# A change to a kernel

A Trainium2 kernel in Tile. Each change is traced through the code before it is run; then its result is given, and at the end why.

## The inputs

From the reference program:

~~~python
D_MODEL = 1024
BATCH = 1
SEQ = 1024
DEPTH = 1
HD = 64
QBLK = 128
A_GROUPS = 3
A_HEADS = 8
A_PATTERNS = ((128, 1), (512, 4), (2048, 16))
A_QKV_W = A_GROUPS * A_HEADS * HD
BRANCH_W = A_HEADS * HD
B_HEADS = 8
B_KV = 2
NSA_CMP_BLK = 32
NSA_CMP_STRIDE = 16
NSA_CMP_HIDDEN = 256
NSA_SEL_BLK = 64
NSA_N_SEL = 16
NSA_WINDOW = 512
C_HEADS = 8
C_KV = 2
C_WINDOW = 128
N_BRANCH = 3
DEEPNORM_ALPHA = (2 * DEPTH) ** 0.25
DEEPNORM_BETA = (8 * DEPTH) ** -0.25
LN_EPS = 1e-5
NEG = -1e30
FORCE_SCORE = 1e4
ATTN_SCALE = HD ** -0.5
IN_WIDTHS = (A_QKV_W, A_QKV_W, A_QKV_W, BRANCH_W,
             B_HEADS * HD, B_KV * HD, B_KV * HD, B_KV * HD, B_KV * HD, B_KV * HD, B_KV * HD,
             BRANCH_W, B_HEADS * 3,
             C_HEADS * HD, C_KV * HD, C_KV * HD, BRANCH_W,
             N_BRANCH * D_MODEL)
IN_COLS = sum(IN_WIDTHS)
kernel_name = "hybrid_dilated_nsa_swa_gated_deepnorm"
_drawn_inputs = setup_inputs
def setup_inputs(seed: int = 0) -> dict:
    key = jax.random.key(seed)
    ks = jax.random.split(key, 11)
    x = jax.random.normal(ks[0], (BATCH, SEQ, D_MODEL), jnp.float32)
    w_in = jax.random.normal(ks[1], (DEPTH, D_MODEL, IN_COLS), jnp.float32) * D_MODEL ** -0.5
    b_in = 0.02 * jax.random.normal(ks[2], (DEPTH, IN_COLS), jnp.float32)
    w_cmp1 = jax.random.normal(ks[3], (DEPTH, 2, NSA_CMP_BLK * HD, NSA_CMP_HIDDEN), jnp.float32) * (NSA_CMP_BLK * HD) ** -0.5
    w_cmp2 = jax.random.normal(ks[4], (DEPTH, 2, NSA_CMP_HIDDEN, HD), jnp.float32) * NSA_CMP_HIDDEN ** -0.5
    cmp_pos = 0.02 * jax.random.normal(ks[5], (DEPTH, 2, NSA_CMP_BLK, HD), jnp.float32)
    sinks = 0.5 * jax.random.normal(ks[6], (DEPTH, C_HEADS), jnp.float32)
    w_branch = jax.random.normal(ks[7], (DEPTH, N_BRANCH, BRANCH_W, D_MODEL), jnp.float32) * (BRANCH_W ** -0.5 * DEEPNORM_BETA)
    w_out = jax.random.normal(ks[8], (DEPTH, D_MODEL, D_MODEL), jnp.float32) * (D_MODEL ** -0.5 * DEEPNORM_BETA)
    ln_g = 1.0 + 0.02 * jax.random.normal(ks[9], (DEPTH, D_MODEL), jnp.float32)
    ln_b = 0.02 * jax.random.normal(ks[10], (DEPTH, D_MODEL), jnp.float32)
    return {"x": x, "w_in": w_in, "b_in": b_in, "w_cmp1": w_cmp1, "w_cmp2": w_cmp2,
            "cmp_pos": cmp_pos, "sinks": sinks, "w_branch": w_branch, "w_out": w_out,
            "ln_g": ln_g, "ln_b": ln_b}
def setup_inputs(seed=0):
    import zlib
    import numpy as np
    out = dict(_drawn_inputs(seed))
    spreads = {}
    factors = {'b_in': 8.0, 'cmp_pos': 64.0, 'sinks': 23.617, 'ln_g': 8.107, 'ln_b': 8.315}
    for name, (base, spread) in spreads.items():
        noise = np.random.default_rng([zlib.crc32(name.encode()), seed]).standard_normal(out[name].shape)
        drawn = base * np.exp(spread * noise) if base else spread * noise
        out[name] = __import__('jax').numpy.asarray(drawn.astype(out[name].dtype))
    for name, factor in factors.items():
        out[name] = (out[name] * factor).astype(out[name].dtype)
    return out
~~~

## The kernel

This version passes the check below. Parts that the changes do not touch are left out, as marked.

~~~python
from contextlib import ExitStack
import numpy as np
import concourse.bass as bass
import concourse.tile as tile
from concourse import mybir
from concourse._compat import with_exitstack
F32 = mybir.dt.float32
F32R = mybir.dt.float32r
AF = mybir.ActivationFunctionType
OP = mybir.AluOpType
PSUM = bass.MemoryType.PSUM
P = 128
S = 1024
D = 1024
KT = 8
NB = 8
BIG = 1.0e30
# ... lines 18 to 20 left out
SEL_W, CMP_W = 1024, 120
TILES = {}
# ... lines 23 to 31 left out
    TILES[_x] = _n
# ... lines 33 to 35 left out
        TILES[_x, _p] = _n
# ... lines 37 to 41 left out
NT = _n
# ... lines 43 to 46 left out
    at = dict(zip(names, np.concatenate([[0], np.cumsum(w)[:-1]])))
    cols = np.zeros((NT, P), np.int64)
    i = np.arange(P)
    for key, n in TILES.items():
        if isinstance(key, str):
            cols[n] = at[key] + i
        elif key[0] in ("aq", "ak", "av"):
# ... lines 54 to 61 left out
def _constants():
# ... lines 63 to 66 left out
    sel = np.where(d >= 0, d, BIG).astype(f)
    v = np.arange(P)[None, :]
    far = np.where(v > p, p + 512 - v, BIG).astype(f)
    u = np.arange(CMP_W)[None, :]
    d = p - 16 * (u - 56) - 31
    cmp_ = np.where(d >= 0, d, BIG).astype(f)
    i, r = p % 32, p // 32
    v = np.arange(256)[None, :]
    d = i + 224 - v
    g1 = np.where((d >= 0) & (d <= 128), 4 * d, BIG).astype(f)
    g2 = np.where((d >= 0) & (d <= 512) & (d % 4 == 0), 4 * d, BIG).astype(f)
    d = 4 * i + r + 128 - v
    g0 = np.where((d >= 0) & (d <= 128), d, BIG).astype(f)
    d = p + 128 - v
# ... lines 81 to 88 stand in the diff
B_STRIP = SEL_W + P + CMP_W
TAP = None
# ... lines 91 to 94 left out
def trunk(ctx: ExitStack, tc: tile.TileContext, xt, x, w, wg, bt, bg, w1, w2, pos, sinks, wbr, wout,
          lng, lnb, const, out):
    nc = tc.nc
# ... lines 98 to 199 stand in the diff
            st = ap.tile([P, B_STRIP], F32, tag="strip", name=f"ast{p}{s}")
# ... lines 201 to 207 stand in the diff
        (q0, k0, v0), (q1, k1, v1), (q2, k2, v2) = t[0], t[1], t[2]
        v1, v2 = [v.rearrange("p (r c) d -> p r c d", r=4) for v in (v1, v2)]
# ... lines 210 to 216 stand in the diff
                wid = 32 * (b + 1)
                n0 = 256 if b else 128
                npad = nch * P
# ... lines 220 to 236 stand in the diff
                                     k0[hs, (b + 1) * P - n0:(b + 1) * P], start=True, stop=True)
                    e2 = e[:, :2 * npad].rearrange("p (g c) -> p g c", g=2)
                    if wid < npad:
                        nc.gpsimd.memset(e2[:, :, wid:], BIG)
                    st = strips[s]
                    st2 = st[:, :512].rearrange("p (g c) -> p g c", g=2)
# ... lines 243 to 247 left out
                    nc.vector.tensor_tensor_reduce(
                        e[:, 2 * npad:tot], ps0[:, s, :n0], st[:, 768 - n0:768], 1.0, mn[:, s:s + 1],
                        OP.add, OP.min, mn[:, s:s + 1])
                    nc.scalar.activation(e, e, AF.Exp, bias=mn[:, s:s + 1], scale=-1.0,
# ... lines 252 to 254 left out
                pt0 = []
                for s in range(2):
# ... lines 257 to 264 stand in the diff
                        nc.tensor.transpose(tq[:, j], e[:, (n1 + j) * P:(n1 + j + 1) * P], ident)
                    evac_copy(pts[s][:, bl], tp[:, :n1])
                    z = ap.tile([P, 2, P], F32, tag="pt0", name="apt0", bufs=3)
                    pt0.append(z)
                    evac_copy(z[:, :n0 // P], tq[:, :n0 // P])
# ... lines 270 to 275 left out
            for r in range(4):
                for i, v in enumerate((v1, v2)):
                    for c in range(nch):
                        for s in range(2):
                            nc.tensor.matmul(
                                pvn[64 * s:64 * s + 64, r], v[:, r, c, 64 * s:64 * s + 64],
                                pts[s][:, :, i * nch + c, 32 * r:32 * r + 32], start=False,
                                stop=(r == 3 and i == 1 and c == nch - 1), skip_group_check=True)
            nc.vector.tensor_copy(
                y[:, gb * 512:(gb + 1) * 512].rearrange("p (b i r) -> p b r i", b=4, r=4),
                pvn.rearrange("p r b i -> p b r i"))
# ... lines 287 to 347 stand in the diff
            for j in range(4):
                pp = 4 * c + j
                st = ap.tile([P, 2, 63], F32, tag="cst", name="cst")
                nc.vector.tensor_scalar(
                    st, k2[:, :, pp:pp + 8 * 62 + 1:8], pt[:, pp:pp + 1], None, op0=OP.add)
                nc.tensor.matmul(ph, st.rearrange("p a b -> p (a b)"), wc[:, j], start=(pp == 0), stop=(pp == 15))
        x1 = ap.tile([126, 256], F32, tag="tmp", name="cx", bufs=3)
        nc.scalar.copy(x1, ph)
        x2 = ap.tile([126, 256], F32, tag="tmp", name="cx2", bufs=3)
        nc.vector.tensor_mul(x2, x1, x1)
        nc.vector.tensor_scalar(x2, x2, 0.044715, 1.0, op0=OP.mult, op1=OP.add)
        nc.vector.tensor_mul(x2, x2, x1)
# ... lines 360 to 366 stand in the diff
        nc.vector.tensor_copy(hT, tp)
        wt = ap.tile([P, 2, 64], F32, tag="cw2", name="cw2")
        load(wt, w2[which])
# ... lines 370 to 376 stand in the diff
                                 start=(c == 0), stop=(c == 1), skip_group_check=True)
        t = ap.tile([P, 64], F32, tag="kc", name="kct", bufs=4)
        nc.vector.memset(t, 0.0)
# ... lines 380 to 390 stand in the diff
                                 start=(c == 0 and s == 0), stop=(c == 1), skip_group_check=True)
# ... lines 392 to 425 stand in the diff
        for b in range(NB):
            nsel = (b + 1) * P
            near = min(b + 1, 4) * P
            far = P if b >= 4 else 0
            tot = near + far + 64
            pts = []
            for s in range(2):
                st = strips[s]
# ... lines 434 to 437 left out
                mn = ap.tile([P, 3], F32, tag="mn", name="bmn", bufs=4)
                den = ap.tile([P, 3], F32, tag="den", name="bden", bufs=4)
# ... lines 440 to 455 stand in the diff
                                                   OP.add, OP.min, mn[:, 1:2])
                scores(ps[:, P:P + 64], qs, kc, s, b, slice(0, 64))
                co = 1152 + 56 - 8 * b
                nc.vector.tensor_tensor_reduce(e2[:, near + far:], ps[:, P:P + 64], st[:, co:co + 64], 1.0, INIT,
                                               OP.add, OP.min, mn[:, 2:3])
                parts = ((e2[:, near + far:], 2, 0), (e1[:, :], 0, 1), (e2[:, :near + far], 1, 2))
# ... lines 462 to 465 left out
                nc.vector.tensor_mul(rc, rc, gts[:, b, 3 * h:3 * h + 3])
                for e, i, g in parts:
                    nc.vector.tensor_scalar(e, e, rc[:, g:g + 1], None, op0=OP.mult)
                units = [(e1, j, P) for j in range(b + 1)] + [(e2, j, P) for j in range((near + far) // P)]
                units += [(e2, (near + far) // P, 64)]
# ... lines 471 to 477 stand in the diff
                    if nf:
                        evac_copy(pt[:, u0:u0 + nf], tp[:, :nf])
                    if nf < len(us):
# ... lines 481 to 487 stand in the diff
            for j, v in enumerate(vs):
                for s in range(2):
                    nc.tensor.matmul(pv[64 * s:64 * s + 64, b % 4], v[:, 64 * s:64 * s + 64], pts[s][:, j],
                                     start=(j == 0), stop=False, skip_group_check=True)
            for s in range(2):
                nc.tensor.matmul(pv[64 * s:64 * s + 64, b % 4], vc[:, s], pts[s][:63, len(vs)],
                                 start=False, stop=True, skip_group_check=True)
            if b % 4 == 3:
                nc.vector.tensor_copy(y[:, (b - 3) * P:(b + 1) * P], pv.rearrange("p a b -> p (a b)"))
        tap(f"yb{p}", y)
        store_y(("b", p), y)
    def c_attention(p, qs, ks, v):
# ... lines 500 to 506 stand in the diff
            n = 256 if b else 128
# ... lines 508 to 514 stand in the diff
                e = ap.tile([P, 257], F32, tag="e", name="ce", bufs=3)
                rows.append(e)
                scores(ps[:, s, :n], qs, ks, s, b, slice((b + 1) * P - n, (b + 1) * P))
                nc.vector.tensor_tensor_reduce(e[:, :n], ps[:, s, :n], strips[s][:, 256 - n:256], 1.0,
                                               nsink[:, h:h + 1], OP.add, OP.min, mn[:, s:s + 1])
                nc.vector.tensor_copy(e[:, n:n + 1], nsink[:, h:h + 1])
                nc.scalar.activation(e[:, :n + 1], e[:, :n + 1], AF.Exp, bias=mn[:, s:s + 1], scale=-1.0,
# ... lines 522 to 528 stand in the diff
                for j in range(nk):
                    nc.tensor.transpose(tp[:, s, j], e[:, j * P:(j + 1) * P], ident)
# ... lines 531 to 537 stand in the diff
                                     pt[:, s, j], start=(j == 0), stop=(j == nk - 1), skip_group_check=True)
            if b % 4 == 3:
# ... lines 540 to 606 stand in the diff
                if ib == 2:
                    nc.scalar.copy(mhl[d][0][:, c], mm[:, c])
                    nc.gpsimd.tensor_sub(mhl[d][1][:, c], mm[:, c], mhl[d][0][:, c].bitcast(F32))
# ... lines 610 to 619 stand in the diff
    gb = gslot("lng")
    load(gb, lng.to_broadcast([P, D]))
    bb = gslot("lnb")
    load(bb, lnb.to_broadcast([P, D]))
    for b in range(NB):
        c = slice(b * P, (b + 1) * P)
        xr = gslot(f"xres{b}")
        load(xr, x[c, :])
# ... lines 628 to 634 stand in the diff
                nc.tensor.matmul(ps, mh[:, c], lo[:, ch], start=False, stop=False)
                nc.tensor.matmul(ps, ml[:, c], hi[:, ch], start=False, stop=(k == KT - 1))
            nc.vector.scalar_tensor_tensor(xr[:, ch], xr[:, ch], ALPHA, ps, op0=OP.mult, op1=OP.add,
                                           accum_out=sm[:, h:h + 1])
        mu = ep.tile([P, 4], F32, tag="mu", name="mu")
        nc.vector.tensor_add(mu[:, 0:1], sm[:, 0:1], sm[:, 1:2])
        nc.vector.tensor_scalar(mu[:, 1:2], mu[:, 0:1], -1.0 / D, None, op0=OP.mult)
        sq = gslot(f"sq{b}")
        nc.scalar.activation(sq, xr, AF.Square, bias=mu[:, 1:2], scale=1.0, accum_out=mu[:, 2:3])
        v_ = ep.tile([P, 4], F32, tag="vv", name="vv")
# ... lines 645 to 664 left out
def layout(inputs):
    g = {k: np.asarray(v) for k, v in inputs.items()}
    x = np.ascontiguousarray(g["x"][0])
    cols, gate = _columns()
    w_in, b_in = g["w_in"][0], g["b_in"][0]
    perm = np.concatenate([np.where(np.arange(P) < 64, 64 * p + np.arange(P), 64 * (p + 3) + np.arange(P))
                           for p in range(4)])
    wbr = np.stack([g["w_branch"][0, 0], g["w_branch"][0, 1][perm], g["w_branch"][0, 2][perm]])
    a = {
# ... lines 674 to 682 stand in the diff
        "sinks": g["sinks"].reshape(1, 8),
        "wbr": np.ascontiguousarray(wbr.reshape(3, 4, P, 8, P).transpose(0, 3, 2, 1, 4)).reshape(3, 8, P, 512),
        "wout": np.ascontiguousarray(g["w_out"][0].reshape(KT, P, D)),
        "lng": g["ln_g"].reshape(1, D),
        "lnb": g["ln_b"].reshape(1, D),
        "const": _constants(),
# ... lines 689 to 696 left out
~~~

## The check

Each version is built for the chip and then run in the instruction-level simulator with its race detector on. The run must end, and the outputs must be finite and agree with the reference within bounds. A version can fail by a data race, a semaphore race, a deadlock, NaN or inf, wrong values, a read of memory that it has not written, or a refusal by the build. The simulator fills memory that was never written with NaN and refuses most reads of bytes that still belong to an earlier tile. Tile gives a tile its slot at its first write; tiles of one tag take their slots in the order in which the code first writes them, while other ready work may be reordered; a deadlock over slots is found when the kernel is built.

## Change 1, to the kernel above

~~~diff
--- before.py
+++ after.py
@@ -81,8 +81,9 @@
     c = np.where((d >= 0) & (d <= 127), d, BIG).astype(f)
     ident = np.eye(P, dtype=f)
     rows = (p >= 31).astype(f)
-    return np.concatenate([ident, rows, sel, far, cmp_, g1, g2, g0, c], axis=1)
-C_ID, C_ROW, C_SEL = 0, 128, 129
+    summ = ((np.arange(P)[:, None] % 32) == np.arange(24)[None, :]).astype(f)
+    return np.concatenate([ident, rows, summ, sel, far, cmp_, g1, g2, g0, c], axis=1)
+C_ID, C_ROW, C_SUM, C_SEL = 0, 128, 129, 153
 C_A = C_SEL + SEL_W + P + CMP_W
 C_C = C_A + 768
 C_ALL = C_C + 256
@@ -98,102 +99,205 @@
     a_slope = [float(2.0 ** (-8.0 * (i + 1) / 24)) for i in range(24)]
     b_slope = [float(2.0 ** -(i + 1)) for i in range(8)]
     cpool = ctx.enter_context(tc.tile_pool(name="cpool", bufs=1))
-    wpool = ctx.enter_context(tc.tile_pool(name="wpool", bufs=2))
-    psum = ctx.enter_context(tc.tile_pool(name="psum", bufs=2, space=PSUM))
+    psum = ctx.enter_context(tc.tile_pool(name="psum", bufs=8, space=PSUM))
     dram = ctx.enter_context(tc.tile_pool(name="dram", bufs=1, space=bass.MemoryType.DRAM))
-    con = cpool.tile([P, C_ALL], F32, name="con")
-    ident = con[:, C_ID:C_ID + P]
+    ident = cpool.tile([P, P], F32, name="ident")
     btile = cpool.tile([P, NT], F32, name="btile")
-    btq = cpool.tile([P, NT], F32, name="btq")
-    bth = cpool.tile([P, NT], F32, name="bth")
-    xh = [cpool.tile([P, S], F32R, tag=f"xh{k}", name=f"xh{k}") for k in range(KT)]
-    xl = [cpool.tile([P, S], F32R, tag=f"xl{k}", name=f"xl{k}") for k in range(KT)]
     sink = cpool.tile([P, 8], F32, name="sink")
     nsink = cpool.tile([P, 8], F32, name="nsink")
+    gts = cpool.tile([P, 8, 24], F32, name="gts")
+    rowm = cpool.tile([P, 1], F32, name="rowm")
     ydram = {}
-    engs = [nc.sync]
-    def load(dst, src, e=0):
-        engs[e % len(engs)].dma_start(out=dst, in_=src)
-    def load_x(k):
-        raw = wpool.tile([P, S], F32, tag="raw", name=f"xr{k}", bufs=3)
-        load(raw, xt[k])
-        nc.scalar.copy(xh[k], raw)
-        nc.vector.tensor_sub(xl[k], raw, xh[k].bitcast(F32))
-    def weights(src, n, name, q=1024):
-        raw = wpool.tile([P, q], F32, tag="raw", name=f"wr_{name}", bufs=3)
-        hi = wpool.tile([P, q], F32R, tag="whi", name=f"wh_{name}")
-        lo = wpool.tile([P, q], F32R, tag="wlo", name=f"wl_{name}")
-        load(raw, src)
-        nc.scalar.copy(hi, raw)
-        nc.gpsimd.tensor_sub(lo, raw, hi.bitcast(F32))
-        return hi, lo
-    def product(ps, hi, lo, mh, ml, m=P, nk=KT):
-        for k in range(nk):
-            h, l = hi[:, k * m:(k + 1) * m], lo[:, k * m:(k + 1) * m]
-            nc.tensor.matmul(ps, h, mh[k], start=(k == 0), stop=False)
-            nc.tensor.matmul(ps, h, ml[k], start=False, stop=False)
-            nc.tensor.matmul(ps, l, mh[k], start=False, stop=(k == nk - 1))
-    def halves(ts, h):
-        return [t[:, h * 512:(h + 1) * 512] for t in ts]
-    def dense(key, evac):
-        n = TILES[key]
-        hi, lo = weights(w[n], n, f"d{n}")
-        for h in range(2):
-            ps = psum.tile([P, 512], F32, tag="dn", name=f"dn{n}_{h}")
-            product(ps, hi, lo, halves(xh, h), halves(xl, h))
-            evac(h, ps)
-        return n
-    def scaled(o, ps, n, eng=None):
-        nc.scalar.activation(o, ps, AF.Identity, bias=btq[:, n:n + 1], scale=-0.125)
-    def biased(o, ps, n):
-        nc.scalar.activation(o, ps, AF.Identity, bias=btile[:, n:n + 1], scale=1.0)
+    hdram = {}
+    def load(dst, src):
+        nc.sync.dma_start(out=dst, in_=src)
+    def store(dst, src):
+        nc.sync.dma_start(out=dst, in_=src)
     cnt = {"ev": 0}
     def evac_copy(o, i):
         cnt["ev"] += 1
-        if cnt["ev"] % 2:
+        if cnt["ev"] % 3:
             nc.scalar.copy(o, i)
         else:
             nc.vector.tensor_copy(o, i)
-    att = tc.tile_pool(name="att", bufs=2)
-    ap = att.__enter__()
-    def slot(name, dt=F32, shape=(P, 1024)):
-        return ap.tile(list(shape), dt, tag="g", name=name, bufs=11)
+    def mm3(ps, hi, lo, mh, ml, first, last):
+        n = len(mh)
+        for k in range(n):
+            h, l = hi[:, k * P:(k + 1) * P], lo[:, k * P:(k + 1) * P]
+            nc.tensor.matmul(ps, h, mh[k], start=(first and k == 0), stop=False, skip_group_check=True)
+            nc.tensor.matmul(ps, h, ml[k], start=False, stop=False, skip_group_check=True)
+            nc.tensor.matmul(ps, l, mh[k], start=False, stop=(last and k == n - 1), skip_group_check=True)
+    XOPS = ("b11", "b21", "t2", "t1", "b22", "t3", "t4")
+    dpool = tc.tile_pool(name="dpool", bufs=2)
+    dp = dpool.__enter__()
+    xh = {o: [dp.tile([P, 512], F32R, name=f"xh_{o}{j}", bufs=1) for j in range(4)] for o in XOPS}
+    xl = {o: [dp.tile([P, 512], F32R, name=f"xl_{o}{j}", bufs=1) for j in range(4)] for o in XOPS}
+    wgt = dp.tile([P, KT, 32], F32, tag="raw", name="wgt", bufs=2)
+    load(wgt, wg)
+    gsum = [psum.tile([P, 512], F32, tag="ps", name=f"gs{h}") for h in range(2)]
+    for j in range(4):
+        r1 = dp.tile([P, S], F32, tag="out", name=f"xr1{j}", bufs=4)
+        r2 = dp.tile([P, S], F32, tag="out", name=f"xr2{j}", bufs=4)
+        load(r1, xt[j])
+        load(r2, xt[4 + j])
+        for k, r in ((j, r1), (4 + j, r2)):
+            for h in range(2):
+                g = k % 4
+                nc.tensor.matmul(gsum[h][32 * g:32 * g + 32], wgt[:, k], r[:, h * 512:(h + 1) * 512],
+                                 start=(k < 4), stop=(k >= 4), skip_group_check=True, tile_position=(0, 32 * g))
+        v = {"b11": r1[:, :512], "b21": r2[:, :512], "b22": r2[:, 512:]}
+        b12 = r1[:, 512:]
+        for o in ("t1", "t2", "t3", "t4"):
+            v[o] = dp.tile([P, 512], F32, tag="st", name=f"x{o}{j}", bufs=4)
+        def xsplit(o, j=j, v=v):
+            nc.scalar.copy(xh[o][j], v[o])
+            nc.vector.tensor_sub(xl[o][j], v[o], xh[o][j].bitcast(F32))
+        xsplit("b11")
+        nc.gpsimd.tensor_sub(v["t1"], b12, v["b11"])
+        nc.gpsimd.tensor_sub(v["t2"], v["b22"], v["t1"])
+        xsplit("t2")
+        xsplit("t1")
+        xsplit("b21")
+        nc.gpsimd.tensor_sub(v["t3"], v["b22"], b12)
+        nc.gpsimd.tensor_sub(v["t4"], v["b21"], v["t2"])
+        xsplit("t3")
+        xsplit("b22")
+        xsplit("t4")
+    load(btile, bt)
+    def small_setup():
+        load(ident, const[:, C_ID:C_ID + P])
+        load(rowm, const[:, C_ROW:C_ROW + 1])
+        load(sink, sinks.to_broadcast([P, 8]))
+        nc.vector.tensor_scalar(nsink, sink, -1.0, None, op0=OP.mult)
+    def gates_b():
+        selm = dp.tile([P, 24], F32, tag="sel", name="selm", bufs=1)
+        load(selm, const[:, C_SUM:C_SUM + 24])
+        bgb = dp.tile([P, 24], F32, tag="sel2", name="bgb", bufs=1)
+        load(bgb, bg.to_broadcast([P, 24]))
+        gx = dp.tile([P, S], F32, tag="out", name="gx", bufs=4)
+        for h in range(2):
+            nc.scalar.copy(gx[:, h * 512:(h + 1) * 512], gsum[h])
+        gp = psum.tile([P, 8, 24], F32, tag="ps", name="gp")
+        for b in range(8):
+            nc.tensor.matmul(gp[:, b], gx[:, b * P:(b + 1) * P], selm, start=(b == 0), stop=(b == 7),
+                             skip_group_check=True)
+        nc.vector.tensor_tensor(gts, gp, bgb[:, None, :].to_broadcast([P, 8, 24]), op=OP.add)
+        nc.scalar.activation(gts, gts, AF.Tanh, scale=0.5)
+        nc.vector.tensor_scalar(gts, gts, 0.5, 0.5, op0=OP.mult, op1=OP.add)
+        nc.vector.tensor_scalar(gts[:, 0, 0:24:3], gts[:, 0, 0:24:3], rowm, None, op0=OP.mult)
+    def dense_pair(k1, k2):
+        n1, n2 = TILES[k1], TILES[k2]
+        raw = dp.tile([P, 2, 1024], F32, tag="raw", name=f"w{n1}", bufs=2)
+        load(raw[:, 0], w[n1])
+        load(raw[:, 1], w[n2])
+        if k1[0] in ("aq", "bq", "cq"):
+            nc.vector.tensor_scalar(raw, raw, -0.125, None, op0=OP.mult)
+            b1, b2 = btq[:, n1:n1 + 1], btq[:, n2:n2 + 1]
+        else:
+            b1, b2 = btile[:, n1:n1 + 1], btile[:, n2:n2 + 1]
+        v = {"a11": raw[:, 0, :512], "a12": raw[:, 0, 512:], "a22": raw[:, 1, 512:]}
+        a21 = raw[:, 1, :512]
+        for o in ("s1", "s2", "s3", "s4"):
+            v[o] = dp.tile([P, 512], F32, tag="st", name=f"{o}_{n1}", bufs=4)
+        hi, lo = {}, {}
+        def split(o):
+            hi[o] = dp.tile([P, 512], F32R, tag="wop", name=f"h{o}_{n1}", bufs=20)
+            lo[o] = dp.tile([P, 512], F32R, tag="wop", name=f"l{o}_{n1}", bufs=20)
+            nc.scalar.copy(hi[o], v[o])
+            nc.gpsimd.tensor_sub(lo[o], v[o], hi[o].bitcast(F32))
+        split("a11")
+        nc.vector.tensor_add(v["s1"], a21, v["a22"])
+        nc.vector.tensor_sub(v["s2"], v["s1"], v["a11"])
+        nc.vector.tensor_sub(v["s3"], v["a11"], a21)
+        nc.vector.tensor_sub(v["s4"], v["a12"], v["s2"])
+        for o in ("s2", "s1", "a12", "s3", "s4", "a22"):
+            split(o)
+        ps = [psum.tile([P, 512], F32, tag="ps", name=f"dn{n1}_{i}") for i in range(5)]
+        tm = {o: dp.tile([P, 512], F32, tag="tm", name=f"{o}{n1}", bufs=6) for o in ("c1", "c2", "c5", "c3")}
+        def prod(i, a, b, first, last):
+            mm3(ps[i], hi[a], lo[a], xh[b], xl[b], first, last)
+        o1 = dp.tile([P, S], F32, tag="out", name=f"o{n1}", bufs=4)
+        o2 = dp.tile([P, S], F32, tag="out", name=f"o{n2}", bufs=4)
+        def half(o, h, key, src):
+            if folded(key):
+                return (o.rearrange("p (r c) -> p c r", r=4)[:, h * 128:(h + 1) * 128],
+                        src.rearrange("p (c r) -> p c r", r=4))
+            return o[:, h * 512:(h + 1) * 512], src
+        prod(0, "a11", "b11", True, True)
+        nc.scalar.copy(tm["c1"], ps[0])
+        prod(1, "s2", "t2", True, True)
+        nc.vector.tensor_add(tm["c2"], ps[1], tm["c1"])
+        prod(2, "s1", "t1", True, True)
+        nc.scalar.activation(tm["c5"], ps[2], AF.Identity, bias=b2, scale=1.0)
+        prod(0, "a12", "b21", False, True)
+        d, e = half(o1, 0, k1, ps[0])
+        nc.scalar.activation(d, e, AF.Identity, bias=b1, scale=1.0)
+        prod(3, "s3", "t3", True, True)
+        nc.vector.tensor_add(tm["c3"], ps[3], tm["c2"])
+        d, e = half(o2, 1, k2, tm["c3"])
+        nc.gpsimd.tensor_add(d, e, half(o2, 1, k2, tm["c5"])[1])
+        prod(2, "s4", "b22", False, True)
+        d, e = half(o1, 1, k1, ps[2])
+        nc.vector.scalar_tensor_tensor(d, e, b1, half(o1, 1, k1, tm["c2"])[1], op0=OP.add, op1=OP.add)
+        prod(4, "a22", "t4", True, True)
+        d, e = half(o2, 0, k2, ps[4])
+        nc.vector.scalar_tensor_tensor(d, e, b2, half(o2, 0, k2, tm["c3"])[1], op0=OP.add, op1=OP.add)
+        for k, o in ((k1, o1), (k2, o2)):
+            if k[0] == "av" or k in ("bsv", "bwv", "cv"):
+                v_ = dp.tile([P, 8, P], F32, tag="out", name="vt", bufs=4)
+                to_tokens(o, v_)
+                o = v_.rearrange("p a b -> p (a b)")
+            elif k[0] == "aq" and k[2] == 0:
+                q_ = dp.tile([P, S], F32, tag="out", name="qt", bufs=4)
+                for h in range(2):
+                    c = slice(512 * h, 512 * h + 512)
+                    nc.scalar.copy(q_[:, c].rearrange("p (b r i) -> p b r i", b=4, r=4),
+                                   o[:, c].rearrange("p (b i r) -> p b r i", b=4, r=4))
+                o = q_
+            hdram[k] = dram.tile([P, S], F32, name=f"h{TILES[k]}")
+            store(hdram[k], o)
+    def folded(key):
+        return key[0] in ("aq", "ak", "av") and key[2] > 0
     def to_tokens(vt, v):
         for h in range(2):
-            tp = psum.tile([P, 4, P], F32, tag="tr", name="tv")
+            tp = psum.tile([P, 4, P], F32, tag="ps", name="tv")
             for j in range(4):
                 nc.tensor.transpose(tp[:, j], vt[:, (4 * h + j) * P:(4 * h + j + 1) * P], ident)
             evac_copy(v[:, 4 * h:4 * h + 4], tp)
+    btq = cpool.tile([P, NT], F32, name="btq")
+    nc.vector.tensor_scalar(btq, btile, -0.125, None, op0=OP.mult)
+    pairs = [(("cq", 0), ("cq", 1)), (("cq", 2), ("cq", 3)), ("ck", "cv")]
+    for p in (0, 2):
+        for g in range(3):
+            pairs += [((t, p, g), (t, p + 1, g)) for t in ("aq", "ak", "av")]
+    pairs += [("bck", "bcv"), ("bsk", "bwk"), ("bsv", "bwv"), (("bq", 0), ("bq", 1)), (("bq", 2), ("bq", 3))]
+    for br in "abc":
+        pairs += [((br + "g", p), (br + "g", p + 1)) for p in (0, 2)]
+    for b in range(3):
+        pairs += [(("mg", b, d), ("mg", b, d + 1)) for d in range(0, 8, 2)]
+    for i, (k1, k2) in enumerate(reversed(pairs)):
+        dense_pair(k1, k2)
+        if i == 0:
+            small_setup()
+        if i == 1:
+            gates_b()
+    dpool.__exit__(None, None, None)
+    att = tc.tile_pool(name="att", bufs=2)
+    ap = att.__enter__()
+    con = ap.tile([P, C_ALL - C_SEL], F32, name="con", bufs=1)
+    load(con, const[:, C_SEL:])
+    def slot(name, dt=F32, shape=(P, 1024)):
+        return ap.tile(list(shape), dt, tag="g", name=name, bufs=26)
+    def fetch(key, name, shape=(P, 1024)):
+        t = slot(name, shape=shape)
+        load(t if len(shape) == 2 else t.rearrange("p a b -> p (a b)"), hdram[key])
+        return t
     def store_y(key, y):
         ydram[key] = dram.tile([P, S], F32, name="y_%s%d" % key)
-        nc.sync.dma_start(out=ydram[key], in_=y)
-    def a_dense(p):
-        t = {}
-        for g in range(3):
-            q = slot(f"aq{p}{g}")
-            k = slot(f"ak{p}{g}")
-            n = TILES["aq", p, g]
-            def evq(h, ps, q=q, n=n):
-                scaled(q[:, h * 512:(h + 1) * 512].rearrange("p (b r i) -> p b r i", b=4, r=4),
-                       ps.rearrange("p (b i r) -> p b r i", b=4, r=4), n)
-            dense(("aq", p, g), evq)
-            n = TILES["ak", p, g]
-            def evk(h, ps, k=k, n=n, g=g):
-                if g == 0:
-                    biased(k[:, h * 512:(h + 1) * 512], ps, n)
-                else:
-                    biased(k.rearrange("p (r c) -> p r c", r=4)[:, :, h * 128:(h + 1) * 128],
-                           ps.rearrange("p (c r) -> p r c", r=4), n)
-            dense(("ak", p, g), evk)
-            vt = slot(f"avt{p}{g}")
-            n = TILES["av", p, g]
-            def evv(h, ps, k=vt, n=n, g=g):
-                evk(h, ps, k, n, g)
-            dense(("av", p, g), evv)
-            v = slot(f"av{p}{g}", shape=(P, 8, P))
-            to_tokens(vt, v)
-            t[g] = (q, k, v)
-        return t
+        store(ydram[key], y)
+    def a_load(p):
+        return {g: (fetch(("aq", p, g), f"aq{p}{g}"), fetch(("ak", p, g), f"ak{p}{g}"),
+                    fetch(("av", p, g), f"av{p}{g}", (P, 8, P))) for g in range(3)}
     def a_attention(p, t):
         strips = []
         for s in range(2):
@@ -201,7 +305,7 @@
             h = 2 * p + s
             for i, g in enumerate((1, 2, 0)):
                 nc.vector.tensor_scalar(st[:, 256 * i:256 * i + 256],
-                                        con[:, C_A + 256 * i:C_A + 256 * i + 256],
+                                        con[:, C_A - C_SEL + 256 * i:C_A - C_SEL + 256 * i + 256],
                                         a_slope[8 * g + h], None, op0=OP.mult)
             strips.append(st)
         y = slot(f"ya{p}")
@@ -210,7 +314,7 @@
         for gb in range(2):
             nch = gb + 1
             pts = [ap.tile([P, 4, 2 * nch, P], F32, tag="pt", name=f"apt{p}{gb}{s}", bufs=3) for s in range(2)]
-            pv = psum.tile([P, 4, P], F32, tag="pv", name=f"apv{p}{gb}", bufs=1)
+            pv = psum.tile([P, 4, P], F32, tag="ps", name=f"apv{p}{gb}")
             pvn = pv.rearrange("p r (b i) -> p r b i", b=4)
             for bl in range(4):
                 b = 4 * gb + bl
@@ -220,17 +324,17 @@
                 tot = 2 * npad + n0
                 mn = ap.tile([P, 2], F32, tag="mn", name="amn", bufs=4)
                 den = ap.tile([P, 2], F32, tag="den", name="aden", bufs=4)
-                ps0 = psum.tile([P, 2, 256], F32, tag="s", name="as0", bufs=3)
+                ps0 = psum.tile([P, 2, 256], F32, tag="ps", name="as0")
                 rows = []
                 for s in range(2):
                     hs = slice(64 * s, 64 * s + 64)
                     e = ap.tile([P, tot], F32, tag="e", name="ae", bufs=3)
                     rows.append(e)
-                    ps = psum.tile([P, 2, 256], F32, tag="s", name="as1", bufs=3)
+                    ps = psum.tile([P, 2, 256], F32, tag="ps", name="as1")
                     for i, (q, k) in enumerate(((q1, k1), (q2, k2))):
                         for r in range(4):
                             nc.tensor.matmul(ps[32 * r:32 * r + 32, i, :wid],
-                                             q[hs, b * P + 32 * r:b * P + 32 * r + 32],
+                                             q[hs, 256 * r + 32 * b:256 * r + 32 * b + 32],
                                              k[hs, 256 * r:256 * r + wid], start=True, stop=True,
                                              tile_position=(64 * s, 32 * r))
                     nc.tensor.matmul(ps0[:, s, :n0], q0[hs, b * P:(b + 1) * P],
@@ -257,8 +361,8 @@
                     e = rows[s]
                     nc.vector.tensor_scalar(e, e, rc[:, s:s + 1], None, op0=OP.mult)
                     n1 = 2 * nch
-                    tp = psum.tile([P, 4, P], F32, tag="tr", name="atp")
-                    tq = psum.tile([P, 2, P], F32, tag="tr", name="atq") if nch == 2 else tp[:, 2:4]
+                    tp = psum.tile([P, 4, P], F32, tag="ps", name="atp")
+                    tq = psum.tile([P, 2, P], F32, tag="ps", name="atq") if nch == 2 else tp[:, 2:4]
                     for j in range(n1):
                         nc.tensor.transpose(tp[:, j], e[:, j * P:(j + 1) * P], ident)
                     for j in range(n0 // P):
@@ -287,61 +391,40 @@
         tap(f"ya{p}", y)
         store_y(("a", p), y)
     def qstack(key, name):
-        n = TILES[key]
+        t = fetch(key, name)
         qs = [slot(f"{name}{s}", F32R) for s in range(2)]
-        def ev(h, ps):
-            t = ap.tile([P, 512], F32, tag="tmp", name="qt", bufs=3)
-            scaled(t, ps, n)
-            c = slice(h * 512, (h + 1) * 512)
-            for s in range(2):
-                a, b = slice(64 * s, 64 * s + 64), slice(64 - 64 * s, 128 - 64 * s)
-                nc.vector.tensor_copy(qs[s][a, c], t[a])
-                nc.vector.tensor_sub(qs[s][b, c], t[a], qs[s][a, c].bitcast(F32))
-        dense(key, ev)
-        return qs
-    def split_k(t, ks, kl, c):
         for s in range(2):
             a, b = slice(64 * s, 64 * s + 64), slice(64 - 64 * s, 128 - 64 * s)
-            nc.vector.tensor_copy(ks[s][a, c], t[a])
-            nc.scalar.copy(ks[s][b, c], t[a])
-            nc.vector.tensor_sub(kl[a, c], t[a], ks[s][a, c].bitcast(F32))
+            nc.scalar.copy(qs[s][a], t[a])
+            nc.gpsimd.tensor_sub(qs[s][b], t[a], qs[s][a].bitcast(F32))
+        return qs
+    def split_k(t, ks, kl):
+        for s in range(2):
+            a, b = slice(64 * s, 64 * s + 64), slice(64 - 64 * s, 128 - 64 * s)
+            nc.vector.tensor_copy(ks[s][a], t[a])
+            nc.scalar.copy(ks[s][b], t[a])
+            nc.gpsimd.tensor_sub(kl[a], t[a], ks[s][a].bitcast(F32))
     def kstack(key):
-        n = TILES[key]
+        t = fetch(key, key)
         ks = [slot(f"{key}{s}", F32R) for s in range(2)]
         kl = slot(f"{key}l", F32R)
-        def ev(h, ps):
-            t = ap.tile([P, 512], F32, tag="tmp", name="kt", bufs=3)
-            biased(t, ps, n)
-            split_k(t, ks, kl, slice(h * 512, (h + 1) * 512))
-        dense(key, ev)
+        split_k(t, ks, kl)
         return ks, kl
-    def vtokens(key):
-        n = TILES[key]
-        vt = slot(f"{key}t")
-        dense(key, lambda h, ps: biased(vt[:, h * 512:(h + 1) * 512], ps, n))
-        v = slot(key, shape=(P, 8, P))
-        to_tokens(vt, v)
-        return v
     def scores(ps, qs, ks, s, b, cols):
         kk, kl = ks
         hs = slice(64 * s, 64 * s + 64)
         nc.tensor.matmul(ps, qs[s][:, b * P:(b + 1) * P], kk[s][:, cols], start=True, stop=False)
         nc.tensor.matmul(ps, qs[s][hs, b * P:(b + 1) * P], kl[hs, cols], start=False, stop=True)
     def b_compress(which):
-        key = ("bck", "bcv")[which]
-        n = TILES[key]
+        kt = fetch(("bck", "bcv")[which], f"kt{which}")
         k2 = slot(f"k2{which}", shape=(P, 2, 512))
         pt = ap.tile([P, 16], F32, tag="pos", name=f"pos{which}")
         load(pt, pos[which])
-        def ev(h, ps):
-            p2 = ps.rearrange("p (m o) -> p o m", o=2)
+        for s in range(2):
             for o in range(2):
-                for s in range(2):
-                    a = slice(64 * s, 64 * s + 64)
-                    nc.scalar.activation(k2[64 * o:64 * o + 64, s, 256 * h:256 * h + 256], p2[a, o],
-                                         AF.Identity, bias=btile[a, n:n + 1], scale=1.0)
-        dense(key, ev)
-        ph = psum.tile([126, 256], F32, tag="s", name=f"ph{which}", bufs=3)
+                (nc.scalar.copy if o else nc.vector.tensor_copy)(
+                    k2[64 * o:64 * o + 64, s], kt[64 * s:64 * s + 64, o::2])
+        ph = psum.tile([126, 256], F32, tag="ps", name=f"ph{which}")
         for c in range(4):
             wc = slot(f"w1_{which}{c}", shape=(P, 4, 256))
             load(wc, w1[which, c])
@@ -360,7 +443,7 @@
         th = ap.tile([126, 256], F32, tag="tmp", name="cth", bufs=3)
         nc.scalar.activation(th, x2, AF.Tanh, scale=float(np.sqrt(2.0 / np.pi)))
         nc.vector.scalar_tensor_tensor(x1, th, 1.0, x1, op0=OP.add, op1=OP.mult)
-        tp = psum.tile([P, 2, 126], F32, tag="tr", name="ctp")
+        tp = psum.tile([P, 2, 126], F32, tag="ps", name="ctp")
         for c in range(2):
             nc.tensor.transpose(tp[:, c], x1[:, c * P:(c + 1) * P], ident[:126, :126])
         hT = ap.tile([P, 2, 126], F32, tag="cst", name="chT")
@@ -370,7 +453,7 @@
         return hT, wt
     def b_kcmp():
         hT, wt = b_compress(0)
-        po = psum.tile([P, 64], F32, tag="s", name="pkc", bufs=3)
+        po = psum.tile([P, 64], F32, tag="ps", name="pkc")
         for s in range(2):
             for c in range(2):
                 nc.tensor.matmul(po[64 * s:64 * s + 64, :63], wt[:, c], hT[:, c, 63 * s:63 * s + 63],
@@ -380,11 +463,11 @@
         nc.vector.tensor_scalar(t[:, :63], po[:, :63], 0.5, None, op0=OP.mult)
         ks = [ap.tile([P, 64], F32R, tag="kc", name=f"kc{s}", bufs=4) for s in range(2)]
         kl = ap.tile([P, 64], F32R, tag="kc", name="kcl", bufs=4)
-        split_k(t, ks, kl, slice(0, 64))
+        split_k(t, ks, kl)
         return ks, kl
     def b_vcmp():
         hT, wt = b_compress(1)
-        po = psum.tile([63, 2, 64], F32, tag="s", name="pvc", bufs=3)
+        po = psum.tile([63, 2, 64], F32, tag="ps", name="pvc")
         for s in range(2):
             for c in range(2):
                 nc.tensor.matmul(po[:, s], hT[:, c, 63 * s:63 * s + 63], wt[:, c],
@@ -392,34 +475,11 @@
         v = ap.tile([63, 2, 64], F32, tag="vc", name="vc", bufs=1)
         nc.vector.tensor_scalar(v, po, 0.5, None, op0=OP.mult)
         return v
-    def b_gates():
-        raw = wpool.tile([P, 192], F32, tag="raw", name="wr_g", bufs=3)
-        hi = wpool.tile([P, 192], F32R, tag="whi", name="wh_g")
-        lo = wpool.tile([P, 192], F32R, tag="wlo", name="wl_g")
-        load(raw, wg)
-        nc.scalar.copy(hi, raw)
-        nc.gpsimd.tensor_sub(lo, raw, hi.bitcast(F32))
-        bgt = ap.tile([24, 1], F32, tag="bgt", name="bgt", bufs=1)
-        load(bgt, bg)
-        bgh = ap.tile([24, 1], F32, tag="bgh", name="bgh", bufs=1)
-        nc.vector.tensor_scalar(bgh, bgt, 0.5, None, op0=OP.mult)
-        th = slot("gth", shape=(24, 1024))
-        for h in range(2):
-            ps = psum.tile([24, 512], F32, tag="dn", name="dng")
-            product(ps, hi, lo, halves(xh, h), halves(xl, h), m=24)
-            nc.scalar.activation(th[:, h * 512:(h + 1) * 512], ps, AF.Tanh, bias=bgh, scale=0.5)
-        tp = psum.tile([P, 8, 24], F32, tag="tr", name="gtp")
-        for b in range(8):
-            nc.tensor.transpose(tp[:, b], th[:, b * P:(b + 1) * P], ident[:24, :24])
-        g = ap.tile([P, 8, 24], F32, tag="gts", name="gts", bufs=1)
-        nc.vector.tensor_scalar(g, tp, 0.5, 0.5, op0=OP.mult, op1=OP.add)
-        nc.vector.tensor_scalar(g[:, 0, 0:24:3], g[:, 0, 0:24:3], con[:, C_ROW:C_ROW + 1], None, op0=OP.mult)
-        return g
     def b_attention(p, qs, kse, kwi, kc, vse, vwi, vc, gts):
         strips = []
         for s in range(2):
             st = ap.tile([P, B_STRIP], F32, tag="strip", name=f"bst{p}{s}")
-            nc.vector.tensor_scalar(st, con[:, C_SEL:C_SEL + B_STRIP], b_slope[p + 4 * s], None, op0=OP.mult)
+            nc.vector.tensor_scalar(st, con[:, 0:B_STRIP], b_slope[p + 4 * s], None, op0=OP.mult)
             strips.append(st)
         y = slot(f"yb{p}")
         pv = None
@@ -440,16 +500,16 @@
                 init = INIT
                 for c in range(0, nsel, 512):
                     n = min(512, nsel - c)
-                    ps = psum.tile([P, 512], F32, tag="s", name="bs1", bufs=3)
+                    ps = psum.tile([P, 512], F32, tag="ps", name="bs1")
                     scores(ps[:, :n], qs, kse, s, b, slice(c, c + n))
                     nc.vector.tensor_tensor_reduce(e1[:, c:c + n], ps[:, :n], st[:, so + c:so + c + n], 1.0, init,
                                                    OP.add, OP.min, mn[:, 0:1])
                     init = mn[:, 0:1]
-                ps = psum.tile([P, 512], F32, tag="s", name="bs2", bufs=3)
+                ps = psum.tile([P, 512], F32, tag="ps", name="bs2")
                 scores(ps[:, :near], qs, kwi, s, b, slice((b + 1) * P - near, (b + 1) * P))
                 nc.vector.tensor_tensor_reduce(e2[:, :near], ps[:, :near], st[:, 1024 - near:1024], 1.0, INIT,
                                                OP.add, OP.min, mn[:, 1:2])
-                ps = psum.tile([P, 512], F32, tag="s", name="bs3", bufs=3)
+                ps = psum.tile([P, 512], F32, tag="ps", name="bs3")
                 if far:
                     scores(ps[:, :P], qs, kwi, s, b, slice((b - 4) * P, (b - 3) * P))
                     nc.vector.tensor_tensor_reduce(e2[:, near:near + P], ps[:, :P], st[:, 1024:1152], 1.0, mn[:, 1:2],
@@ -471,7 +531,7 @@
                 pt = ap.tile([P, 16, P], F32, tag="pt", name="bpt", bufs=3)
                 for u0 in range(0, len(units), 4):
                     us = units[u0:u0 + 4]
-                    tp = psum.tile([P, 4, P], F32, tag="tr", name="btp")
+                    tp = psum.tile([P, 4, P], F32, tag="ps", name="btp")
                     for j, (e, k, n) in enumerate(us):
                         nc.tensor.transpose(tp[:n, j], e[:, k * P:k * P + n], ident)
                     nf = sum(n == P for _, _, n in us)
@@ -481,7 +541,7 @@
                         evac_copy(pt[:64, u0 + nf], tp[:64, nf])
                 pts.append(pt)
             if b % 4 == 0:
-                pv = psum.tile([P, 4, P], F32, tag="pv", name="bpv", bufs=1)
+                pv = psum.tile([P, 4, P], F32, tag="ps", name="bpv")
             vs = [vse[:, j] for j in range(b + 1)]
             vs += [vwi[:, b + 1 - near // P + j] for j in range(near // P)]
             vs += [vwi[:, b - 4]] if far else []
@@ -500,7 +560,7 @@
         strips = []
         for s in range(2):
             st = ap.tile([P, B_STRIP], F32, tag="strip", name=f"cst{p}{s}")
-            nc.vector.tensor_scalar(st[:, :256], con[:, C_C:C_C + 256], b_slope[p + 4 * s], None, op0=OP.mult)
+            nc.vector.tensor_scalar(st[:, :256], con[:, C_C - C_SEL:C_C - C_SEL + 256], b_slope[p + 4 * s], None, op0=OP.mult)
             strips.append(st)
         y = slot(f"yc{p}")
         for b in range(NB):
@@ -508,7 +568,7 @@
             nk = n // P
             den = ap.tile([P, 2], F32, tag="den", name="cden", bufs=4)
             mn = ap.tile([P, 2], F32, tag="mn", name="cmn", bufs=4)
-            ps = psum.tile([P, 2, 256], F32, tag="s", name="cs", bufs=3)
+            ps = psum.tile([P, 2, 256], F32, tag="ps", name="cs")
             rows = []
             for s in range(2):
                 h = p + 4 * s
@@ -522,7 +582,7 @@
                                      accum_out=den[:, s:s + 1])
             rc = ap.tile([P, 2], F32, tag="rc", name="crc", bufs=4)
             nc.vector.reciprocal(rc, den)
-            tp = psum.tile([P, 2, 2, P], F32, tag="tr", name="ctp")
+            tp = psum.tile([P, 2, 2, P], F32, tag="ps", name="ctp")
             for s in range(2):
                 e = rows[s]
                 nc.vector.tensor_scalar(e[:, :n], e[:, :n], rc[:, s:s + 1], None, op0=OP.mult)
@@ -531,7 +591,7 @@
             pt = ap.tile([P, 2, 2, P], F32, tag="pt", name="cpt", bufs=3)
             evac_copy(pt[:, :, :nk], tp[:, :, :nk])
             if b % 4 == 0:
-                pv = psum.tile([P, 4, P], F32, tag="pv", name="cpv", bufs=1)
+                pv = psum.tile([P, 4, P], F32, tag="ps", name="cpv")
             for j in range(nk):
                 for s in range(2):
                     nc.tensor.matmul(pv[64 * s:64 * s + 64, b % 4], v[:, b + 1 - nk + j, 64 * s:64 * s + 64],
@@ -540,67 +600,55 @@
                 nc.vector.tensor_copy(y[:, (b - 3) * P:(b + 1) * P], pv.rearrange("p a b -> p (a b)"))
         tap(f"yc{p}", y)
         store_y(("c", p), y)
-    load(btile, bt)
-    nc.vector.tensor_scalar(btq, btile, -0.125, None, op0=OP.mult)
-    nc.vector.tensor_scalar(bth, btile, 0.5, None, op0=OP.mult)
-    for k in range(KT):
-        load_x(k)
-    load(con, const)
-    load(sink, sinks.to_broadcast([P, 8]))
-    nc.vector.tensor_scalar(nsink, sink, -1.0, None, op0=OP.mult)
-    ks = kstack("ck")
-    v = vtokens("cv")
+    ks, v = kstack("ck"), fetch("cv", "cv", (P, 8, P))
     for p in range(4):
         c_attention(p, qstack(("cq", p), f"cq{p}"), ks, v)
     for p in range(4):
-        a_attention(p, a_dense(p))
+        a_attention(p, a_load(p))
     kc, vc = b_kcmp(), b_vcmp()
-    gts = b_gates()
     kse, kwi = kstack("bsk"), kstack("bwk")
-    vse, vwi = vtokens("bsv"), vtokens("bwv")
+    vse, vwi = fetch("bsv", "bsv", (P, 8, P)), fetch("bwv", "bwv", (P, 8, P))
     for p in range(4):
         b_attention(p, qstack(("bq", p), f"bq{p}"), kse, kwi, kc, vse, vwi, vc, gts)
     att.__exit__(None, None, None)
     ep = ctx.enter_context(tc.tile_pool(name="ep", bufs=2))
-    def gslot(name, dt=F32):
-        return ep.tile([P, S], dt, tag="g", name=name, bufs=24)
+    def gslot(name, dt=F32, bufs=46):
+        return ep.tile([P, S], dt, tag="g", name=name, bufs=bufs)
     merged = [None] * 8
     mhl = [None] * 8
     for ib, br in enumerate("cab"):
         bi = "abc".index(br)
         yh, yl = [], []
         for p in range(4):
-            yr = gslot(f"yr{br}{p}")
+            yr, gr = gslot(f"yr{br}{p}"), gslot(f"gr{br}{p}")
             load(yr, ydram[br, p])
-            n = TILES[br + "g", p]
+            load(gr, hdram[br + "g", p])
             h_, l_ = gslot(f"yh{br}{p}", F32R), gslot(f"yl{br}{p}", F32R)
             yh.append(h_)
             yl.append(l_)
-            def ev(h, ps, yr=yr, n=n, h_=h_, l_=l_):
-                c = slice(h * 512, (h + 1) * 512)
-                t = ep.tile([P, 512], F32, tag="t", name="gt", bufs=4)
-                nc.scalar.activation(t, ps, AF.Tanh, bias=bth[:, n:n + 1], scale=0.5)
-                nc.vector.scalar_tensor_tensor(t, t, 1.0, yr[:, c], op0=OP.add, op1=OP.mult)
-                u = ep.tile([P, 512], F32, tag="t", name="gu", bufs=4)
-                nc.vector.scalar_tensor_tensor(u, ps, btile[:, n:n + 1], t, op0=OP.add, op1=OP.mult)
-                nc.vector.tensor_scalar(t, u, 0.25, None, op0=OP.mult)
-                nc.vector.tensor_copy(h_[:, c], t)
-                nc.gpsimd.tensor_sub(l_[:, c], t, h_[:, c].bitcast(F32))
-            dense((br + "g", p), ev)
+            t = gslot(f"gt{br}{p}")
+            nc.scalar.activation(t, gr, AF.Tanh, scale=0.5)
+            nc.vector.scalar_tensor_tensor(t, t, 1.0, yr, op0=OP.add, op1=OP.mult)
+            nc.vector.scalar_tensor_tensor(t, t, 0.25, gr, op0=OP.mult, op1=OP.mult)
+            nc.scalar.copy(h_, t)
+            nc.gpsimd.tensor_sub(l_, t, h_.bitcast(F32))
         for d in range(8):
-            n = TILES["mg", bi, d]
             th = gslot(f"th{br}{d}")
-            def ev(h, ps, th=th, n=n):
-                nc.scalar.activation(th[:, h * 512:(h + 1) * 512], ps, AF.Tanh, bias=bth[:, n:n + 1], scale=0.5)
-            dense(("mg", bi, d), ev)
-            hi, lo = weights(wbr[bi, d], 0, f"b{bi}{d}", q=512)
+            load(th, hdram["mg", bi, d])
+            nc.scalar.activation(th, th, AF.Tanh, scale=0.5)
+            raw = ep.tile([P, 512], F32, tag="wr", name=f"wr{br}{d}", bufs=3)
+            hi = ep.tile([P, 512], F32R, tag="wh", name=f"wh{br}{d}", bufs=2)
+            lo = ep.tile([P, 512], F32R, tag="wl", name=f"wl{br}{d}", bufs=2)
+            load(raw, wbr[bi, d])
+            nc.scalar.copy(hi, raw)
+            nc.gpsimd.tensor_sub(lo, raw, hi.bitcast(F32))
             mm = gslot(f"m{br}{d}")
             if ib == 2:
                 mhl[d] = gslot(f"mh{d}", F32R), gslot(f"ml{d}", F32R)
             for h in range(2):
                 c = slice(h * 512, (h + 1) * 512)
-                ps = psum.tile([P, 512], F32, tag="dn", name="dbr")
-                product(ps, hi, lo, halves(yh, h), halves(yl, h), nk=4)
+                ps = psum.tile([P, 512], F32, tag="ps", name="dbr")
+                mm3(ps, hi, lo, [t[:, c] for t in yh], [t[:, c] for t in yl], True, True)
                 nc.vector.scalar_tensor_tensor(mm[:, c], th[:, c], 1.0, ps, op0=OP.add, op1=OP.mult)
                 if ib:
                     nc.gpsimd.tensor_add(mm[:, c], mm[:, c], merged[d][:, c])
@@ -610,10 +658,9 @@
             merged[d] = mm
     wo = []
     for k in range(KT):
-        raw = wpool.tile([P, S], F32, tag="raw", name=f"wor{k}", bufs=3)
+        raw = gslot(f"wor{k}")
         load(raw, wout[k])
-        hi = cpool.tile([P, S], F32R, tag=f"xh{k}", name=f"woh{k}")
-        lo = cpool.tile([P, S], F32R, tag=f"xl{k}", name=f"wol{k}")
+        hi, lo = gslot(f"woh{k}", F32R), gslot(f"wol{k}", F32R)
         nc.scalar.copy(hi, raw)
         nc.vector.tensor_sub(lo, raw, hi.bitcast(F32))
         wo.append((hi, lo))
@@ -628,7 +675,7 @@
         sm = ep.tile([P, 4], F32, tag="sm", name="sm")
         for h in range(2):
             ch = slice(h * 512, (h + 1) * 512)
-            ps = psum.tile([P, 512], F32, tag="dn", name="do")
+            ps = psum.tile([P, 512], F32, tag="ps", name="do")
             for k in range(KT):
                 (mh, ml), (hi, lo) = mhl[k], wo[k]
                 nc.tensor.matmul(ps, mh[:, c], hi[:, ch], start=(k == 0), stop=False)
@@ -674,9 +721,9 @@
         "xt": np.ascontiguousarray(x.T).reshape(KT, P, S),
         "x": x,
         "w": np.ascontiguousarray(w_in[:, cols].reshape(KT, P, NT, P).transpose(2, 1, 0, 3)).reshape(NT, P, KT * P),
-        "wg": np.ascontiguousarray(w_in[:, gate].reshape(KT, P, 24).transpose(1, 0, 2)).reshape(P, KT * 24),
+        "wg": np.pad(w_in[:, gate].reshape(KT, P, 24).transpose(1, 0, 2), ((0, 0), (0, 0), (0, 8))),
         "bt": np.ascontiguousarray(b_in[cols].T),
-        "bg": b_in[gate].reshape(24, 1),
+        "bg": b_in[gate].reshape(1, 24),
         "w1": np.ascontiguousarray(g["w_cmp1"][0].reshape(2, 4, 4, P, 256).transpose(0, 1, 3, 2, 4)),
         "w2": np.ascontiguousarray(g["w_cmp2"][0].reshape(2, 2, P, 64).transpose(0, 2, 1, 3)),
         "pos": np.ascontiguousarray(g["cmp_pos"][0].reshape(2, 16, P).transpose(0, 2, 1)),
~~~

### Trace

1. The hunks, in order.
- Constants: `summ` [128,24] goes in after `rows`; C_SEL becomes 153.
- Setup: `wpool`, `bth`, and resident `xh`/`xl` go. PSUM becomes one tag "ps" with 8 bufs. `gts`, `rowm`, `ident` live in cpool.
- New dpool: x operands for seven block products, gate partial sums `gsum`, `gates_b`, `dense_pair`; results go to DRAM tiles `hdram`.
- Attention: tag "g" goes to 26 bufs, `con` holds const from column 153, operands come from `fetch`, q1/q2 are sliced as `256 * r + 32 * b`.
- `qstack`/`split_k` use GpSimd; `b_compress` copies from `kt`; `b_gates` is gone.
- Epilogue: "g" has 46 bufs, gates are read from `hdram`, `mm3` replaces `product`.
- `layout`: `wg` padded to [128,8,32], `bg` [1,24].

2. Constant offsets. Columns are ident 0–127, rows 128, summ 129–152, sel 153. `con` starts at C_SEL, so `con[:, 0:B_STRIP]`, `C_A - C_SEL` = 1272 and `C_C - C_SEL` = 2040 address the same data as before. The offsets agree.

3. Does the block algebra give the product? a11/a12 are tile n1 with k 0–3 / 4–7, a21/a22 the same for n2; b11, b12 are the token halves of `r1`, b21, b22 of `r2`. s1=a21+a22, s2=s1−a11, s3=a11−a21, s4=a12−s2; t1=b12−b11, t2=b22−t1, t3=b22−b12, t4=b21−t2.
c1=a11·b11; c2=c1+s2·t2; c3=c2+s3·t3. C11 = ps[0] = a11·b11+a12·b21. C12 = ps[2]+c2 = s1·t1+s4·b22+c2. C21 = c3+a22·t4, with plus because t4 is b21−t2. C22 = c3+s1·t1. These are Winograd's seven products, and each output gets its own bias once: b2 reaches C22 through `tm["c5"]`, b1 reaches C12 in `scalar_tensor_tensor`. Query weights are scaled by −0.125 and take `btq`.

4. Does reopening ps[0] and ps[2] lose the first sum? `mm3(..., first=False)` puts start=False on the second product. The Trainium skill's PSUM page says a matmul without `first_mm` adds where the written bit is set, and that stop has no effect. A ScalarE read in between changes no bit, and each tile has its own bank. The sums survive.

5. Gates. `wgt[:, k]` gives 32 output rows at `32 * g`, g = k%4, `tile_position=(0, 32 * g)`. For j=0: k=0 starts quadrant 0, k=4 adds to it; j=3: k=3 and k=7 in quadrant 3. Zero regions are bank × quadrant, so no start clears another quadrant. Pad columns write zeros, so all 128 rows of `gsum` are written. `gx[:, block]`.T @ `selm` sums p%32==i over four quadrants and yields [128 tokens, 24]. In `gp` only b=0 starts; blocks 1–7 use disjoint columns whose bits are clear, so they overwrite. 0.5·tanh(0.5x)+0.5 is the sigmoid; `rowm` is loaded in `small_setup` after pair 0, before `gates_b` after pair 1.

6. Could eight PSUM slots deadlock? gs0 and gs1 are held until after pair 1. Pair 0 takes five: 7 live. Pair 1 takes five again as pair 0's are released; slots come from a free pool, so the held two do not block the rest. Then `gp` takes one. In A attention the live set is `pv`, `as0`, `as1`, `tp`, `tq`, under eight. No cycle in program order.

7. Other tags. "wop": 14 tiles per pair of 20, written in the order a11, s2, s1, a12, s3, s4, a22, the order of the products. "out" with 4: an av pair holds o1, o2 and two `vt`, exactly four, and each store frees one. "st" 4 and "tm" 6 cover four tiles per pair. `raw` 2 is free after the splits. The epilogue holds at most about 8 `yh`/`yl` + 8 `merged` + 16 `mhl` + a few, then 16 `wo` + 16 `mhl` + a few, under 46.

8. SBUF in dpool, in bytes. x operands 2·28·2048 = 114688; raw 16384; out 16384; st 8192; wop 40960; tm 12288; sel and sel2 192: 209088. NT comes to 88 tiles (36 A, 4+4+4 gates, 8 queries in B and C, 6+2 keys/values, 24 merge), so cpool is 512+352+352+32+32+768+32 = 2080. Total 211168 against about 212,800. It fits by about 1,600. The epilogue is 46·4096+14336+2080 = 204832 plus small tiles. Attention loses about 92 KiB and gains 60.

9. Layouts. Folded stores put token 4c+r at 256r+c; query block b holds c = 32b..32b+31, which `256 * r + 32 * b` reads. Group 0 queries are permuted to (b r i) before the store, and `k0` stays plain. Values are folded before `to_tokens`, matching `(r c)`. `kt[..., o::2]` has 512 columns, the old `(m o)` split.

10. `btq` is assigned after `dense_pair` is defined but before its first call. Every `hdram` key fetched later appears in `pairs`: cq, ck, cv, three a-kinds, bck..bwv, bq, gates, mg. DRAM tiles with separate names follow the form of `ydram`.

11. GpSimd operands. All are SBUF; `gsum` and `ps` are read only by ScalarE, VectorE. One access is new in kind: `nc.gpsimd.tensor_sub(qs[s][b], t[a], ...)` reads partitions 0–63 and writes 64–127. The skill's GPSIMD page says each core works on its native 16 partitions for `tensor_tensor`; whether an output may start on other partitions it does not say. In the simulator the values would be the shifted difference unless the builder refuses. This stays open.

12. Engine legality elsewhere: `scalar_tensor_tensor(d, e, b1, ...)` and `tensor_add(tm["c2"], ps[1], ...)` have one PSUM input each. `bgb[:, None, :].to_broadcast` repeats a size-1 dim, a read only.

13. Precision: hi and lo are split after the block sums, three products each, so the extra error is a few fp32 roundings. No top-k choice appears in the printed lines.

14. No certain fault was found. The riskiest access is the GpSimd partition shift of step 11, with the dpool space next, closed by the sum in step 8. The second accumulation into ps[0]/ps[2] is closed by `start=(first and k == 0)`. The forecast is a pass, with a build refusal as the main alternative.

Verdict before the run: it passes the check (chance of passing: 77 in 100).

### Result

The version passed the check.

## Why change 1 passed

A near version deadlocked:

~~~text
DeadlockException: Deadlock detected!
Tile wol6_15120 (needed by I-15122, InstTensorTensor from kernel.py::665) is waiting for a slot of tag 'g' of pool 'ep' (bufs=30); all of that tag's slots are held by mh0_14723, mh1_14769, mh2_14815, mh3_14861, mh4_14907, mh5_14953, mh6_14999, mh7_15045, ml0_14724, ml1_14770, ml2_14816, ml3_14862, ml4_14908, ml5_14954, ml6_15000, ml7_15046, woh0_15083, woh1_15089, woh2_15095, woh3_15101, woh4_15107, woh5_15113, woh6_15119, wol0_15084, wol1_15090, wol2_15096, wol3_15102, wol4_15108, wol5_15114, wor6_15117.
[cut]
~~~

From that version to this one:

~~~diff
--- before.py
+++ after.py
@@ -613,5 +613,5 @@
     att.__exit__(None, None, None)
     ep = ctx.enter_context(tc.tile_pool(name="ep", bufs=2))
-    def gslot(name, dt=F32, bufs=30):
+    def gslot(name, dt=F32, bufs=46):
         return ep.tile([P, S], dt, tag="g", name=name, bufs=bufs)
     merged = [None] * 8
~~~

The tightest place shown by a run is the epilogue tag "g" of pool `ep`. `raw = gslot(f"wor{k}")` and `hi, lo = gslot(f"woh{k}", F32R), gslot(f"wol{k}", F32R)` put all sixteen output-weight halves there. The sixteen `mhl` tiles are there too, and the output matmuls read both groups for every block, so no slot of either comes back before the last block: 32 slots. On top come `wor` tiles, then `lng`, `lnb`, `xres`, `sq` and `o`.

The rule is in the code and the message: the tag must hold every tile whose last reader is still ahead. With `bufs=30` the message lists 8 `mh`, 8 `ml`, 7 `woh`, 6 `wol` and `wor6`, exactly 30. The subtraction that writes `wol6` is also a reader of `wor6`, and the matmuls that would free the rest need the weights not yet split, so the build stops. `bufs=46`, the only differing line, leaves 14 slots beyond the 32.

The earlier kernel's `bufs=24` was enough because `wo` lay in `cpool`, under the tags of `xh` and `xl`, and its raw tiles in `wpool`. The 46 slots take 188416 bytes, and with the tags `wr`, `wh` and `wl` and with `cpool` they make 204832 of about 212,800, before the small tiles such as `sm`, `mu` and `vv`.

The trace in hindsight. The forecast was right. Step 7 decided it: "16 `wo` + 16 `mhl` + a few, under 46" is the count that the near version's message confirms, although step 14 ranked the GpSimd shift and the dpool space as riskier. The byte sums hold on recount: 209088 for `dpool`, 2080 for `cpool`, about 1,600 to spare. The pass settles, for the build and simulator, step 11's open doubt about `qs[s][b]` written from `t[a]`; the cores are counted from each operand's start partition. Step 13 leaned on printed lines only, with parts of the kernel left out. The chip itself: not run."}

To carry over. When weights or other long-lived tiles move into a shared rotating tag, count the tiles whose last reader comes only in the final loop, add the larger of the temporaries needed to produce the last of them and the tiles that the final loop itself takes from the tag and holds at once, and compare with `bufs`. Then add the bytes that the larger `bufs` costs.
